# A change to a kernel

A Trainium2 kernel in raw Bass. Each change is traced through the code before it is run; then its result is given, and at the end why.

## The inputs

From the reference program:

~~~python
D_MODEL = 2048
BATCH = 1
SEQ = 256
DEPTH = 1
GLA_W = 3 * D_MODEL // 8
MLSTM_W = 3 * D_MODEL // 8
SGU_W = D_MODEL - GLA_W - MLSTM_W
GLA_HEADS = 4
GLA_DV = GLA_W // GLA_HEADS
GLA_DK = GLA_DV // 2
GLA_GATE_RANK = 16
GLA_GATE_TAU = 16.0
MLSTM_HEADS = 4
MLSTM_DV = MLSTM_W // MLSTM_HEADS
MLSTM_DK = MLSTM_DV // 2
CONV_WIDTH = 4
SGU_GROUPS = 4
SGU_CH = SGU_W // SGU_GROUPS
SGU_BLOCK = 128
REC_CHUNK = 64
D_FF = -(-8 * D_MODEL // 768) * 256
EPS = 1e-6
kernel_name = "hymba_style_gla_mlstm_gmlp_hybrid"
_drawn_inputs = setup_inputs
def setup_inputs(seed: int = 0) -> dict:
    key = jax.random.key(seed)
    ks = jax.random.split(key, 20)
    L, D = DEPTH, D_MODEL
    nrm = lambda k, shape, scale: jax.random.normal(k, shape, jnp.float32) * scale
    p = sum(_proj_sizes())
    gk = GLA_HEADS * GLA_DK
    mk = MLSTM_HEADS * MLSTM_DK
    return {
        "x": nrm(ks[0], (BATCH, SEQ, D), 1.0),
        "norm_mix": 1.0 + nrm(ks[1], (L, D), 0.1),
        "w_in": nrm(ks[2], (L, D, p), D ** -0.5),
        "gla_a2": nrm(ks[3], (L, GLA_GATE_RANK, gk), GLA_GATE_RANK ** -0.5),
        "gla_ab": nrm(ks[4], (L, gk), 0.1),
        "gla_norm": 1.0 + nrm(ks[5], (L, GLA_W), 0.1),
        "ml_conv": nrm(ks[6], (L, CONV_WIDTH, 2 * mk), CONV_WIDTH ** -0.5),
        "ml_ib": nrm(ks[7], (L, MLSTM_HEADS), 0.1),
        "ml_fb": 3.0 + 3.0 * jax.random.uniform(ks[8], (L, MLSTM_HEADS), jnp.float32),
        "ml_norm": 1.0 + nrm(ks[9], (L, MLSTM_W), 0.1),
        "sgu_ln_g": 1.0 + nrm(ks[10], (L, SGU_W), 0.1),
        "sgu_ln_b": nrm(ks[11], (L, SGU_W), 0.1),
        "sgu_w": nrm(ks[12], (L, SGU_GROUPS, SGU_BLOCK, SGU_BLOCK), SGU_BLOCK ** -0.5),
        "sgu_b": 1.0 + nrm(ks[13], (L, SGU_GROUPS, SGU_BLOCK), 0.1),
        "w_out": nrm(ks[14], (L, D, D), D ** -0.5),
        "norm_ffn": 1.0 + nrm(ks[15], (L, D), 0.1),
        "w_gu": nrm(ks[16], (L, D, 2 * D_FF), D ** -0.5),
        "w_down": nrm(ks[17], (L, D_FF, D), D_FF ** -0.5),
        "norm_final": 1.0 + nrm(ks[18], (D,), 0.1),
    }
def setup_inputs(seed=0):
    import zlib
    import numpy as np
    out = dict(_drawn_inputs(seed))
    spreads = {}
    factors = {'gla_ab': 3.929, 'ml_ib': 64.0, 'sgu_ln_b': 2.737}
    for name, (base, spread) in spreads.items():
        noise = np.random.default_rng([zlib.crc32(name.encode()), seed]).standard_normal(out[name].shape)
        drawn = base * np.exp(spread * noise) if base else spread * noise
        out[name] = __import__('jax').numpy.asarray(drawn.astype(out[name].dtype))
    for name, factor in factors.items():
        out[name] = (out[name] * factor).astype(out[name].dtype)
    return out
~~~

## The kernel

This version passes the check below. Parts that the changes do not touch are left out, as marked.

~~~python
from contextlib import ExitStack
import concourse.bass as bass
from concourse import mybir
F32 = mybir.dt.float32
F32R = mybir.dt.float32r
I8 = mybir.dt.int8
ALU = mybir.AluOpType
ACT = mybir.ActivationFunctionType
AX_X = mybir.AxisListType.X
P = 128
D = 2048
T = 256
NB = T // P
H = 4
DV = 192
DK = 96
AW = H * DV
CW = D - 2 * AW
RANK = 16
TAU = 16.0
FF = 5632
EPS = 1e-6
KC = D // P
FC = FF // P
GW = 512
UC = 2
R = 4
# ... lines 28 to 30 left out
MQ, MK, MV, MO, MI, MF = 2320, 2704, 3088, 3856, 4624, 4628
SU, SV = 4632, 5144
IN_GROUPS = [(GQ, GW, 0), (GW, GW, GW), (2048, 272, 2048), (1024, GW, 1024), (1536, GW, 1536),
             (MQ, GW, MQ), (MQ + GW, GW, MQ + GW), (MO + GW, 264, MO + GW),
             (SV, GW, 0), (SU, GW, MQ), (MQ + 1024, GW, MQ + 1024), (MO, GW, MO)]
TOKW = 4632
UPG = KC // UC
UPD = FC // UC
NG_IN, NG_OUT, NG_FF, NG_DN = len(IN_GROUPS), D // GW, FF // GW, D // GW
U_OUT = NG_IN * UPG
U_FF = U_OUT + NG_OUT * UPG
U_DN = U_FF + NG_FF * 2 * UPG
FF_SUMMED = 3
FF_ORDER = [("gate", 3, 0, 0), ("gate", 4, 1, 1), ("gate", 5, 2, 2), ("seven", 0, 3, 3), ("gate", 6, 5, 7), ("gate", 7, 6, 8),
            ("seven", 1, 7, 9), ("up", 3, 9, 13), ("seven", 2, 10, 14)] + [("up", k, 8 + k, 14 + k) for k in range(4, UPG)]
FF_SLOTS = 22
FF_BASE = U_FF + 2 * UPG - FF_SLOTS
SEVEN_END = {k: v + 4 for kind, k, _i, v in FF_ORDER if kind == "seven"}
FF_SLOT_OF = {i - R: i - R for i in range(R)}
# ... lines 50 to 53 left out
FF_SUMS_OF = {_i + d: 2 * _k + 2 for _kind, _k, _i, _v in FF_ORDER if _kind == "seven" for d in range(2)}
def lin(j, m, c=0):
    p, o = j
    return o * m + c if p is None else p * (2 * m) + (o * m + c)
def ring(j, v):
    return (v + 2 * ((j[1] - 1) % 2)) % R
V_DN = FF_BASE + FF_SLOTS * NG_FF
MIX_A, MIX_C, MIX_B = [0, 1, 2], [6, 7], [3, 4, 5]
LEVEL_AT, AT_O_A, AT_OT_A = 38, 70, 82
AT_IF, AT_RAW, AT_AM, AT_MB = 66, 74, 78, 87
CONV_AT = [79, 84, 88, 93]
AT_V, AT_U, AT_LN, AT_MIXED, AT_OT_C = 76, 87, (83, 85), 88, 93
AT_TANH, AT_SC, AT_O_B, AT_OT_B, AT_MO = 95, 96, 99, 103, 100
MIXED_A, MIXED_C, MIXED_B = 6, 10, 16
WARM, WARM_X, WARM_W = 5, 1, 4
X_PARTS = [(0, 256), (256, 256), (512, 512), (1024, 512), (1536, 512)]
X_AHEAD = {1: (1,), 2: (2,), 4: (3, 4)}
X_AT = {0: 0, 1: 1, 2: 2, 4: 3, 6: 4}
LAST = 3
OUT_ORDER = [(n, k) for n in (0, 1) for k in MIX_A + MIX_C] + [(n, k) for n in (0, 1) for k in MIX_B] \
    + [(n, k) for n in (2, 3) for k in range(UPG)]
OUT_DONE = [U_OUT + max(i for i, (m, _k) in enumerate(OUT_ORDER) if m == n) + 1 for n in range(NG_OUT)]
SUMMED = 9
def down_order():
    out, q, v = [], U_DN, V_DN
    odd = [1, 3, 5, 7, 9, 11, 13, 15, 17, 19]
    for half in range(2):
        lead = odd[:2] if half == 0 else []
        between = odd[len(lead):len(lead) + SUMMED - 1]
        rest = sorted(set(range(UPD)) - set(range(0, 2 * SUMMED, 2)) - set(lead) - set(between))
        groups = [("pair", k) for k in lead]
        for i in range(SUMMED):
            groups.append(("seven", 2 * i))
            if i < SUMMED - 1:
                groups.append(("pair", between[i]))
        alone = (2, LAST)[half]
        groups += [("pair", k) for k in rest[:-alone]]
        groups += [("left", k) for k in rest[-alone:]] + [("right", k) for k in rest[-alone:]]
        for kind, k in groups:
            out.append((kind, half, k, q, v))
            q += 2 if kind in ("pair", "seven") else 1
            v += {"pair": 2, "seven": 4}.get(kind, 1)
    return out, v
DOWN, V_END = down_order()
SLOT_OF = {}
for _kind, _half, _k, _q, _v in DOWN:
    SLOT_OF[_q] = _v
    if _kind in ("pair", "seven"):
        SLOT_OF[_q + 1] = _v + 1
SUMMED_AT = [_q for _kind, _half, _k, _q, _v in DOWN if _kind == "seven"]
SUMS_OF = {_q + d: 2 * n + 2 for n, _q in enumerate(SUMMED_AT) for d in range(2)}
LAST_SEVEN = [max(i for i, d in enumerate(DOWN) if d[0] == "seven" and d[1] == h) for h in range(2)]
FIRST_RIGHT = [i for i, d in enumerate(DOWN) if d[1] == 1][0]
SPLIT = [(0, 5), (5, 7), (7, SUMMED)]
SPLIT_AT = [1, 5, 9]
OUT_AT = [112, 116, 123]
OUT_T_AT = [111, 115, 122]
def hybrid_layer(nc, x, norm_mix, w_in, gla_a2, gla_ab, gla_norm, ml_conv, ml_ib, ml_fb, ml_norm,
                 sgu_ln_g, sgu_ln_b, sgu_w, sgu_b, w_out, norm_ffn, w_gu, w_down, norm_final, out):
    ctx = ExitStack()
    with ctx:
        def sb(name, shape, dt=F32, where=None, align=32):
            return (where or ctx).enter_context(nc.sbuf_tensor(name, shape, dt, align_bytes=align))
        sems = {}
        def sem(name):
            if name not in sems:
                sems[name] = ctx.enter_context(nc.semaphore(name))
            return sems[name]
        ident = sb("ident", [P, P])
        cols = sb("cols", [P, 36])
        stat = sb("stat", [P, 96])
        ss_x, ms_x, rs_x = stat[:, 0:2], stat[:, 2:4], stat[:, 4:6]
        ss_h, ms_h, rs_h = stat[:, 6:14], stat[:, 14:16], stat[:, 16:18]
        ss_f, ms_f, rs_f = stat[:, 22:30], stat[:, 30:32], stat[:, 32:34]
        ss_a, ms_a, rs_a = stat[:, 34:42], stat[:, 42:50], stat[:, 50:58]
        minus_half = stat[:, 58:66]
        bn_c = stat[:, 66:78]
        mv_c = stat[:, 78:82]
        rs_c = stat[:, 82:84]
        tot_h, tot_f = stat[:, 84:86], stat[:, 86:88]
        stat_b = sb("stat_b", [P, 80])
# ... lines 135 to 148 left out
        s_hi = sb("s_hi", [P, 10, 4, P], F32R)
        nf_row = sb("nf_row", [P, D])
        junk_f = sb("junk_f", [P, 2 * GW])
        resid = ExitStack()
        x1 = sb("x1", [P, NB, D], where=resid)
        resid.close()
        ff_sum = sb("ff_sum", [P, 2, UC, GW])
        ff_hi = sb("ff_hi", [P, UC, 4, P], F32R)
        ff_lo = sb("ff_lo", [P, UC, 4, P], F32R)
        x1_kept = nc.dram_tensor("x1_kept", (T, D), F32, kind="Internal").ap()
# ... lines 159 to 195 left out
        rowsB = mixT_rows[0:H + 32, P:P + DK]
        x1f = x1[:, :, :].rearrange("p b n -> p (b n)")
        gn_row, mn_row = x1f[:, 0:AW], x1f[:, AW:2 * AW]
        lng_row, lnb_row = x1f[:, 1536:2048], x1f[:, 2048:2560]
# ... lines 200 to 205 left out
        PAD = T + 4
        def a21(t, g0, g1):
            return t[:, 0:4 * SUMMED, :].rearrange("p (g c) t -> p g c t", c=4)[:, g0:g1, 0, P:2 * P]
        def summands(g0, g1):
            return ((s_hi[:, g0:g1, 0:2, :], s_lo[:, g0:g1, :, :], s_32[:, g0:g1, :, :]),
                    (s_hi[:, g0:g1, 2, :], a21(actT_hi, g0, g1), a21(actT_hi32, g0, g1)),
                    (s_hi[:, g0:g1, 3, :], a21(actT_lo, g0, g1), a21(actT_lo32, g0, g1)))
        third_hi, third_lo, third_32 = (t[:, FC - 4:FC - 2, :] for t in (actT_hi, actT_lo, actT_lo32))
        def gl_u(b):
            return tok[:, b, GG:GG + GW]
        def gl_v(b):
            return tok[:, b, GV:GV + GW]
# ... lines 218 to 221 left out
        acc = ctx.enter_context(nc.psum_tensor("acc", [P, 4, GW], F32))
        mx = ctx.enter_context(nc.psum_tensor("mx", [P, 4, GW], F32))
        loaded = [sem(f"w_loaded{s}") for s in range(R)]
        hi_ready, lo_ready, unit_used = sem("w_hi_ready"), sem("w_lo_ready"), sem("unit_used")
        def weights(w, row0, c0, width):
            return w[row0:row0 + UC * P, bass.ds(c0, width)].rearrange("(k p) n -> p k n", p=P)
        block = ctx.enter_context(nc.Block())
        @block.sync
        def _(sp):
            def load(w, u, slot, row0, c0, width, first=False):
                if not first:
                    sp.wait_ge(lo_ready, u - R + 1)
                sp.dma_start(raw[:, slot, 0:UC * width].rearrange("p (k n) -> p k n", k=UC),
                             weights(w, row0, c0, width)).then_inc(loaded[slot], 16)
            def load_x(b, part):
                c0, width = X_PARTS[part]
                sp.dma_start(xin[:, b, c0:c0 + width],
                             x[b * P:(b + 1) * P, c0:c0 + width]).then_inc(sem(f"x_loaded{b}{part}"), 16)
# ... lines 240 to 257 left out
            def load_ff(j, k, i, up):
                summed = FF_SUMS_OF.get(i - R)
                if summed is not None:
                    sp.wait_ge(sem("ff_w_sums"), (j - 1) * 2 * FF_SUMMED + summed)
                sp.wait_ge(lo_ready, j * FF_SLOTS + (FF_BASE + FF_SLOT_OF[i - R] + 1))
                sp.dma_start(raw[:, i % R, :].rearrange("p (k n) -> p k n", k=UC),
                             weights(w_gu, k * UC * P, j * GW + (FF if up else 0), GW)).then_inc(loaded[i % R], 16)
# ... lines 265 to 271 left out
            def load_down(n, k, q):
                if q - R in SUMS_OF:
                    sp.wait_ge(sem("w_sums"), SUMS_OF[q - R])
                sp.wait_ge(lo_ready, SLOT_OF.get(q - R, V_DN + q - R - U_DN) + 1)
                sp.dma_start(raw[:, q % R, :].rearrange("p (k n) -> p k n", k=UC),
                             weights(w_down, k * UC * P, n * GW, GW)).then_inc(loaded[q % R], 16)
# ... lines 278 to 283 left out
            def store(b, q):
                sp.dma_start(out[b * P:(b + 1) * P, q * GW:(q + 1) * GW],
                             x1[:, b, q * GW:(q + 1) * GW]).then_inc(sem("y_stored"), 16)
            for q in range(2):
                sp.wait_ge(sem("y0_by_dve"), q + 1)
# ... lines 289 to 300 left out
        def _(pool):
            chain = [0]
            def link(ins):
                chain[0] += 1
                ins.then_inc(sem("pool_chain"), 1)
                pool.wait_ge(sem("pool_chain"), chain[0])
            def rsqrt_mean(dst, tmp, total, n, eps, done):
                link(pool.tensor_scalar(tmp, total, 1.0 / n, eps, ALU.mult, ALU.add))
                pool.tensor_tensor(dst, tmp, minus_half[:, 0:dst.shape[1]], ALU.pow).then_inc(done, 1)
# ... lines 310 to 319 left out
            for dst, src in ((a2[:, :], gla_a2), (ib_fb[:, 0:1], ml_ib.rearrange("(h a) -> h a", a=1)),
                             (ib_fb[:, 1:2], ml_fb.rearrange("(h a) -> h a", a=1)),
                             (gn_row, gla_norm.partition_broadcast(P)), (mn_row, ml_norm.partition_broadcast(P)),
                             (lng_row, sgu_ln_g.partition_broadcast(P)), (lnb_row, sgu_ln_b.partition_broadcast(P))):
                pool.dma_start(dst, src).then_inc(sem("small_loaded"), 16)
            pool.memset(ones[:, :], 1.0).then_inc(sem("consts"), 1)
# ... lines 326 to 344 left out
            pool.wait_ge(sem("sguw_loaded"), 16)
            pool.affine_select(out=sguw, in_=sguw, compare_op=ALU.is_ge, fill=0.0, base=0,
                               pattern=[[0, H], [-1, P]], channel_multiplier=1).then_inc(sem("sguw_tril"), 1)
            pool.wait_ge(sem("gla_squared"), NB * H)
            rsqrt_mean(rs_a, ms_a, ss_a, DV, EPS, sem("rs_a_ready"))
            pool.wait_ge(sem("bn_ready"), NB)
            rsqrt_mean(rs_c, mv_c.rearrange("p (b k) -> p b k", b=NB)[:, :, 1],
                       mv_c.rearrange("p (b k) -> p b k", b=NB)[:, :, 1], 1, 4 * EPS, sem("rs_c_ready"))
            pool.wait_ge(sem("ml_exp"), 2)
            pool.affine_select(out=scA[:, :, 0:P], in_=scA[:, :, 0:P], compare_op=ALU.is_ge, fill=0.0, base=0,
                               pattern=[[0, H], [1, P]], channel_multiplier=-1).then_inc(sem("ml_causal"), 1)
            pool.affine_select(out=scB[:, :, :], in_=scB[:, :, :], compare_op=ALU.is_ge, fill=0.0, base=0,
                               pattern=[[0, H], [1, P]], channel_multiplier=-1).then_inc(sem("ml_causal"), 1)
            pool.wait_ge(sem("ms_b_ready"), 1)
            rsqrt_mean(rs_b, ms_b, ms_b, 1, EPS, sem("rs_b_ready"))
            pool.wait_ge(sem("mix_lo"), MIXED_B)
            for b in range(NB):
                pool.dma_start(x1[:, b, :], x[b * P:(b + 1) * P, :]).then_inc(sem("x_again"), 16)
            pool.wait_ge(sem("tot_h_ready"), 1)
            rsqrt_mean(rs_h, ms_h, tot_h, D, EPS, sem("rs_h_ready"))
            pool.wait_ge(sem("residual_added"), 2 * NG_OUT)
            for b in range(NB):
                pool.dma_start(x1_kept[b * P:(b + 1) * P, :], x1[:, b, :]).then_inc(sem("x1_stored"), 16)
            pool.wait_ge(unit_used, V_DN)
            pool.wait_ge(sem("gate_used"), 2 * NG_FF)
            pool.wait_ge(sem("up_folded"), 2 * (NG_FF - 1))
            pool.wait_ge(sem("x1_stored"), 16 * NB)
            for b in range(NB):
                pool.dma_start(x1[:, b, :], x1_kept[b * P:(b + 1) * P, :]).then_inc(sem("x1_back"), 16)
            pool.dma_start(nf_row[:, :], norm_final.partition_broadcast(P)).then_inc(sem("nf_loaded"), 16)
            for b in range(NB):
                pool.wait_ge(sem("ms_f_ready"), b + 1)
                pool.tensor_tensor(rs_f[:, b:b + 1], ms_f[:, b:b + 1], minus_half[:, 0:1], ALU.pow)\
                    .then_inc(sem("rs_f_ready"), 1)
        @block.scalar
        def _(act):
            act.dma_start(xin[:, 1, 0:X_PARTS[0][1]], x[P:2 * P, 0:X_PARTS[0][1]]).then_inc(sem("x_loaded10"), 16)
            act.wait_ge(sem("ident_ready"), 1)
            act.activation(stat[:, 88:89], ident[:, 0:1], ACT.Copy).then_inc(sem("table_warm"), 1)
            def high(u, slot, width, uses, fresh=False):
                act.wait_ge(loaded[slot], uses)
                if not fresh:
                    act.wait_ge(unit_used, u - R + 1)
                act.activation(w_hi[:, slot, 0:UC * width], raw[:, slot, 0:UC * width], ACT.Copy)\
                   .then_inc(hi_ready, 1)
            def transposed_high(bank, c, dst, scale, done):
                for i in range(2):
                    act.activation(dst[:, c + i, :], mx[:, bank, i * T:(i + 1) * T], ACT.Copy, scale=scale(c + i))\
                       .then_inc(done, 1)
            def mix_high(batch, bank, c):
                act.wait_ge(sem("mixT_psum"), batch + 1)
                transposed_high(bank, c, mixT_hi, lambda _c: 0.5, sem("mix_hi"))
            def evacuate(g):
                _c0, width, at = IN_GROUPS[g]
                act.wait_ge(unit_used, (g + 1) * UPG)
                if g == 0:
                    act.wait_ge(sem("rs_x_ready"), 1)
# ... lines 402 to 406 left out
                for b in range(NB):
                    act.activation(tok[:, b, at:at + width], acc[:, (g % 2) * 2 + b, 0:width], ACT.Copy,
                                   scale=rs_x[:, b:b + 1]).then_inc(sem("in_out"), 1)
            def softplus(buf, done):
                act.activation(buf, buf, ACT.Exp, scale=-1.0).then_inc(done, 1)
                act.wait_ge(done, 1)
                act.activation(buf, buf, ACT.Ln, bias=1.0).then_inc(done, 1)
            def squares(start, v0, ss, done):
                act.wait_ge(start, 1)
                for b in range(NB):
                    for h in range(H):
                        act.activation(tok[:, b, v0 + h * DV:v0 + (h + 1) * DV],
                                       mx[:, 2 * b + h // 2, (h % 2) * DV:(h % 2 + 1) * DV], ACT.Square,
                                       accum_out=ss[:, b * H + h:b * H + h + 1]).then_inc(done, 1)
            def out_squares(n):
                for b in range(NB):
                    act.wait_ge(sem("residual_added"), 2 * n + b + 1)
                    act.activation(scA[:, 0:2, :].rearrange("p h t -> p (h t)"), x1[:, b, n * GW:(n + 1) * GW],
                                   ACT.Square, accum_out=ss_h[:, b * NG_OUT + n:b * NG_OUT + n + 1])\
                       .then_inc(sem("h_squared"), 1)
                    act.wait_ge(sem("h_squared"), 2 * n + b + 1)
            def out_high(n):
                act.wait_ge(sem("x1T_psum"), n + 1)
                for i in range(2):
                    transposed_high((n % 2) * 2 + i, 4 * n + 2 * i, hT_hi, lambda c: cols[:, KC + c:KC + c + 1],
                                    sem("h2T_hi_ready"))
# ... lines 433 to 443 left out
            for u in range(UPG, U_FF):
# ... lines 445 to 493 left out
                if u == AT_TANH:
                    act.wait_ge(sem("ml_conv_done"), 8)
                    act.activation(gwork[:, 0:H * T], qTf, ACT.Tanh, scale=0.5).then_inc(sem("ml_tanh"), 1)
                    act.activation(gwork[:, H * T:2 * H * T], kTf, ACT.Tanh, scale=0.5).then_inc(sem("ml_tanh"), 1)
                for at, n_in, buf, col, name in ((AT_V, 18, gl_v, 0, "v"), (AT_U, 20, gl_u, MQ, "u")):
                    if u == at:
                        act.wait_ge(sem("in_out"), n_in)
                        act.wait_ge(sem("gla_squared"), NB * H)
# ... lines 502 to 506 left out
                    for b in range(NB):
                        if u == at + 3 + b:
                            act.wait_ge(sem(f"gelu_arg_{name}"), b + 1)
                            act.activation(buf(b), buf(b), ACT.Tanh, scale=GELU_C0).then_inc(sem(f"gelu_tanh_{name}"), 1)
# ... lines 511 to 532 left out
            def gate_silu(used, gates_read=None):
                act.wait_ge(unit_used, used)
                if gates_read is not None:
                    act.wait_ge(sem("act_ready"), gates_read)
                for b in range(NB):
                    act.activation(gate_s[:, b, :], acc[:, b, :], ACT.Silu, scale=rs_h[:, b:b + 1])\
                       .then_inc(sem("gate_used"), 1)
            def act_high(groups, c, kept=None):
                act.wait_ge(sem("actT_psum"), groups)
                act.activation(actT_hi[:, bass.ds(c, 4), :].rearrange("p c t -> p (c t)"),
                               mx[:, 0:2, :].rearrange("p k n -> p (k n)"), ACT.Copy).then_inc(sem("act_hi"), 1)
                if kept is not None:
                    act.activation(actT_lo32[:, bass.ds(kept, 1), P:2 * P].rearrange("p c t -> p (c t)"), mx[:, 0, P:2 * P],
                                   ACT.Copy).then_inc(sem("a21_kept"), 1)
# ... lines 547 to 562 left out
            def ff_high(j, i, v, c0=0):
                act.wait_ge(loaded[i % R], lin(j, 16 * 2 * UPG // R, 16 * ((U_FF + i) // R + 1)))
                act.wait_ge(unit_used, lin(j, FF_SLOTS, FF_BASE + v - R + 1))
                act.activation(w_hi[:, ring(j, v), c0:UC * GW], raw[:, i % R, c0:UC * GW], ACT.Copy).then_inc(hi_ready, 1)
            def ff_sum_high(j, d, v, made):
                act.wait_ge(sem("ff_w_sums"), lin(j, 2 * FF_SUMMED, made - 2 * FF_SUMMED))
                act.wait_ge(unit_used, lin(j, FF_SLOTS, FF_BASE + v - R + 1))
                act.activation(w_hi[:, ring(j, v), :], ff_sum[:, d, :, :].rearrange("p k n -> p (k n)"), ACT.Copy)\
                   .then_inc(hi_ready, 1)
            def gate_up(j, summed=True):
                for kind, k, i, v in FF_ORDER:
                    if kind == "up" and k == 7:
                        act.wait_ge(unit_used, lin(j, FF_SLOTS, FF_BASE + SEVEN_END[2]))
                        act.wait_ge(lo_ready, lin(j, FF_SLOTS, FF_BASE + SEVEN_END[2]))
                        act.activation(ff_sum[:, 0, 0, :], mx[:, 2, :], ACT.Copy).then_inc(sem("p1_kept"), 1)
# ... lines 578 to 592 left out
            def down_square(n, b):
                act.wait_ge(sem("residual_added"), 2 * NG_OUT + 2 * n + b + 1)
                act.activation(junk_f[:, 0:GW], x1[:, b, n * GW:(n + 1) * GW], ACT.Square,
                               accum_out=ss_f[:, b * NG_DN + n:b * NG_DN + n + 1]).then_inc(sem("f_squared"), 1)
                act.wait_ge(sem("f_squared"), 2 * n + b + 1)
            def down_squares(n):
                for b in range(NB):
                    down_square(n, b)
            def down_high(v, q, c0=0):
                act.wait_ge(loaded[q % R], 16 * (q // R + 1))
                act.wait_ge(unit_used, v - R + 1)
                act.activation(w_hi[:, v % R, c0:UC * GW], raw[:, q % R, c0:UC * GW], ACT.Copy).then_inc(hi_ready, 1)
            def sum_high(v, src, made):
                act.wait_ge(sem("w_sums"), made)
                act.wait_ge(unit_used, v - R + 1)
                act.activation(w_hi[:, v % R, :], src[:, :, :].rearrange("p k n -> p (k n)"), ACT.Copy).then_inc(hi_ready, 1)
            def summand_high(g0, g1):
                act.wait_ge(unit_used, V_DN)
                act.wait_ge(sem("act_lo"), NG_FF - 1)
                for hi, _lo, s in summands(g0, g1):
                    act.activation(hi, s, ACT.Copy).then_inc(sem("s_hi_ready"), 1)
# ... lines 614 to 631 left out
            def scaled(b, q, done):
                y = x1[:, b, q * GW:(q + 1) * GW]
                act.activation(y, y, ACT.Copy, scale=rs_f[:, b:b + 1]).then_inc(done, 1)
# ... lines 635 to 643 left out
            act.wait_ge(sem("y1_by_act"), 2)
            act.dma_start(out[P:2 * P, 3 * GW:4 * GW], x1[:, 1, 3 * GW:4 * GW]).then_inc(sem("y_stored"), 16)
        @block.vector
        def _(dve):
            chain = [0]
            def step(ins):
                chain[0] += 1
                ins.then_inc(sem("dve_chain"), 1)
            def settle():
                dve.wait_ge(sem("dve_chain"), chain[0])
            def low(u, slot, width):
                dve.wait_ge(hi_ready, u + 1)
                dve.tensor_tensor(w_lo[:, slot, 0:UC * width], raw[:, slot, 0:UC * width],
                                  w_hi[:, slot, 0:UC * width].bitcast(F32), ALU.subtract).then_inc(lo_ready, 1)
            def transposed_low(bank, c, hi, lo, scale, done):
                for i in range(2):
                    dve.scalar_tensor_tensor(out=lo[:, c + i, :], in0=mx[:, bank, i * T:(i + 1) * T], scalar=scale(c + i),
                                             in1=hi[:, c + i, :].bitcast(F32), op0=ALU.mult, op1=ALU.subtract)\
                       .then_inc(done, 1)
            def mix_low(batch, bank, c):
                dve.wait_ge(sem("mix_hi"), 2 * (batch + 1))
                transposed_low(bank, c, mixT_hi, mixT_lo, lambda _c: 0.5, sem("mix_lo"))
# ... lines 666 to 671 left out
            def gla_logsig():
                dve.wait_ge(sem("gla_pre_psum"), 1)
                dve.wait_ge(sem("rowsT_read"), 2)
                for h in range(H):
                    step(dve.tensor_scalar(cum[:, h, :], mx[0:DK, 2 + h // 2, (h % 2) * T:(h % 2 + 1) * T],
                                           cols96[:, h:h + 1], None, ALU.add))
                settle()
                step(dve.tensor_scalar(g_tmp, cumf, 0.0, None, ALU.min))
                settle()
                dve.scalar_tensor_tensor(out=g_dif, in0=g_tmp, scalar=-2.0, in1=cumf, op0=ALU.mult, op1=ALU.add)\
                   .then_inc(sem("gla_abs"), 1)
            def gla_cumulate():
                dve.wait_ge(sem("gla_sp"), 2)
                dve.wait_ge(sem("consts"), 5)
                step(dve.tensor_tensor(g_tmp, g_tmp, g_dif, ALU.subtract))
                settle()
                for h in range(H):
                    step(dve.tensor_tensor_scan(cum[:, h, :], ones[0:DK, :], g_tmp[:, h * T:(h + 1) * T], 0.0,
                                                ALU.mult, ALU.add))
                settle()
# ... lines 692 to 704 left out
            def gla_products(i):
                half = P >> i
                dve.wait_ge(sem("gla_decay"), i + 1)
                if i > 0:
                    dve.wait_ge(sem("gla_lev_psum"), i + 1)
                d, q, k, g = (t.rearrange("p (n a r) -> p n a r", a=2, r=half) for t in (g_dif, qTf, kTf, g_k))
                dve.tensor_tensor(g_q.rearrange("p (n r) -> p n r", r=half), q[:, :, 1, :], d[:, :, 1, :], ALU.mult)\
                   .then_inc(sem("gla_prod"), 1)
                dve.tensor_tensor(g[:, :, 0, :], k[:, :, 0, :], d[:, :, 0, :], ALU.mult).then_inc(sem("gla_prod"), 1)
# ... lines 714 to 726 left out
            def out_add(n):
                dve.wait_ge(unit_used, OUT_DONE[n])
                dve.wait_ge(sem("x_again"), 16 * NB)
                for b in range(NB):
                    dst = x1[:, b, n * GW:(n + 1) * GW]
                    dve.tensor_tensor(dst, acc[:, 2 * (n % 2) + b, :], dst, ALU.add).then_inc(sem("residual_added"), 1)
            def out_low(n):
                for i in range(2):
                    dve.wait_ge(sem("h2T_hi_ready"), 4 * n + 2 * i + 2)
                    transposed_low((n % 2) * 2 + i, 4 * n + 2 * i, hT_hi, hT_lo, lambda c: cols[:, KC + c:KC + c + 1],
                                   sem("h2T_lo_ready"))
# ... lines 738 to 943 left out
            def up_part(b):
                return up_s[:, b, :]
            def activate_folded(groups, used):
                for b in range(NB):
# ... lines 948 to 950 left out
                    else:
                        dve.wait_ge(unit_used, used)
                    dve.tensor_tensor(up_part(b), acc[:, 2 + b, :], up_part(b), ALU.add).then_inc(sem("up_whole"), 1)
                    if b == 0:
# ... lines 955 to 960 left out
            def activate(used, gates_done):
                dve.wait_ge(unit_used, used)
                dve.wait_ge(sem("gate_used"), gates_done)
                for b in range(NB):
                    dve.scalar_tensor_tensor(out=act_tok[:, b, :], in0=acc[:, 2 + b, :], scalar=rs_h[:, b:b + 1],
                                             in1=gate_s[:, b, :], op0=ALU.mult, op1=ALU.mult)\
                       .then_inc(sem("act_ready"), 1)
            def act_low(groups, c):
                dve.wait_ge(sem("act_hi"), groups)
                d = bass.ds(c, 4)
                dve.tensor_tensor(actT_lo[:, d, :].rearrange("p c t -> p (c t)"), mx[:, 0:2, :].rearrange("p k n -> p (k n)"),
                                  actT_hi[:, d, :].rearrange("p c t -> p (c t)").bitcast(F32), ALU.subtract)\
                   .then_inc(sem("act_lo"), 1)
# ... lines 974 to 1026 left out
            def ff_summands_low():
                dve.wait_ge(sem("ff_hi_ready"), 1)
                flat = ff_hi[:, :, :, :].rearrange("p k s n -> p (k s n)").bitcast(F32)
                dve.tensor_tensor(ff_lo[:, :, :, :].rearrange("p k s n -> p (k s n)"),
                                  ff_sum[:, 1, :, :].rearrange("p k n -> p (k n)"), flat, ALU.subtract)\
                   .then_inc(sem("ff_lo_ready"), 1)
                dve.wait_ge(sem("ff_hi_ready"), 2)
                dve.tensor_tensor(third_lo.rearrange("p c t -> p (c t)"), third_32.rearrange("p c t -> p (c t)"),
                                  third_hi.rearrange("p c t -> p (c t)").bitcast(F32), ALU.subtract)\
                   .then_inc(sem("ff_lo_ready"), 1)
# ... lines 1037 to 1052 left out
            def ff_low(j, i, v, c0=0):
                dve.wait_ge(hi_ready, lin(j, FF_SLOTS, FF_BASE + v + 1))
                dve.tensor_tensor(w_lo[:, ring(j, v), c0:UC * GW], raw[:, i % R, c0:UC * GW],
                                  w_hi[:, ring(j, v), c0:UC * GW].bitcast(F32), ALU.subtract).then_inc(lo_ready, 1)
            def ff_sum_low(j, d, v):
                dve.wait_ge(hi_ready, lin(j, FF_SLOTS, FF_BASE + v + 1))
                dve.tensor_tensor(w_lo[:, ring(j, v), :], ff_sum[:, d, :, :].rearrange("p k n -> p (k n)"),
                                  w_hi[:, ring(j, v), :].bitcast(F32), ALU.subtract).then_inc(lo_ready, 1)
# ... lines 1061 to 1074 left out
            def ff_last_sums(j, i, k):
                a, b = i % R, (i + 1) % R
                dve.wait_ge(sem("ff_w_sums"), lin(j, 2 * FF_SUMMED, 2 * (k - FF_SUMMED) + 1))
                dve.tensor_tensor(ff_sum[:, 1, 0, :], raw[:, b, GW:2 * GW], ff_sum[:, 0, 0, :], ALU.subtract)\
                   .then_inc(sem("ff_t2"), 1)
                dve.wait_ge(sem("ff_t2"), lin(j, FF_SUMMED, k - FF_SUMMED + 1))
                dve.tensor_tensor(ff_sum[:, 1, 1, :], raw[:, a, GW:2 * GW], ff_sum[:, 1, 0, :], ALU.subtract)\
                   .then_inc(sem("ff_w_sums"), 1)
            p1, t6, t7 = (ff_sum[:, i // 2, i % 2, :] for i in range(3))
            def fold_gate(j):
                dve.wait_ge(unit_used, lin(j, FF_SLOTS, FF_BASE + SEVEN_END[2]))
                dve.wait_ge(sem("p1_kept"), lin(j, 1))
                dve.tensor_tensor(t6, mx[:, 3, :], p1, ALU.add).then_inc(sem("t6_made"), 1)
                dve.tensor_tensor(acc[:, 0, :], acc[:, 0, :], p1, ALU.add).then_inc(sem("gate_folded"), 1)
                dve.wait_ge(sem("t6_made"), lin(j, 1))
                dve.tensor_tensor(t7, mx[:, 1, :], t6, ALU.add).then_inc(sem("t7_made"), 1)
                dve.wait_ge(sem("t7_made"), lin(j, 1))
                dve.tensor_tensor(acc[:, 1, :], acc[:, 1, :], t7, ALU.add).then_inc(sem("gate_folded"), 1)
            def fold_up(j):
                dve.wait_ge(sem("act_ready"), lin(j, 2))
                dve.tensor_tensor(up_part(0), mx[:, 0, :], t6, ALU.add).then_inc(sem("up_folded"), 1)
                dve.tensor_tensor(up_part(1), mx[:, 0, :], t7, ALU.add).then_inc(sem("up_folded"), 1)
# ... lines 1097 to 1107 left out
                    if kind == "seven":
                        ff_low(j, i + 1, v + 1, GW)
                        ff_last_sums(j, i, k)
                        ff_sum_low(j, 0, v + 2)
                        ff_sum_low(j, 1, v + 3)
                    if kind == "gate" and k == 4:
                        if opening:
                            activate(FF_SLOTS + FF_BASE, 2)
                        else:
                            activate_folded(lin(j, 1, -1), lin(j, FF_SLOTS, FF_BASE))
                    if kind == "up" and k == 7:
                        fold_up(j)
            first_gate_up()
            gate_up((None, 1), True)
            with dve.Fori(1, NG_FF // 2) as p:
                gate_up((p, 0))
                gate_up((p, 1))
            gate_up((None, NG_FF - 1), summed=False)
            def down_add(n, b, used):
                if n == NG_DN - 1 and b == 0:
                    dve.wait_ge(sem("last_block0"), 1)
                else:
                    dve.wait_ge(unit_used, used)
                dst = x1[:, b, n * GW:(n + 1) * GW]
                dve.tensor_tensor(dst, acc[:, 2 * (n % 2) + b, :], dst, ALU.add).then_inc(sem("residual_added"), 1)
            def norm_row(n, b):
                dve.wait_ge(sem("f_squared"), 2 * n + b + 1)
                dve.wait_ge(sem("nf_loaded"), 16)
                y = x1[:, b, n * GW:(n + 1) * GW]
                dve.scalar_tensor_tensor(out=y, in0=y, scalar=float(D) ** 0.5, in1=nf_row[:, n * GW:(n + 1) * GW],
                                         op0=ALU.mult, op1=ALU.mult).then_inc(sem("nf_times"), 1)
            def down_low(v, q, c0=0):
                dve.wait_ge(hi_ready, v + 1)
                dve.tensor_tensor(w_lo[:, v % R, c0:UC * GW], raw[:, q % R, c0:UC * GW],
                                  w_hi[:, v % R, c0:UC * GW].bitcast(F32), ALU.subtract).then_inc(lo_ready, 1)
            def sum_low(v, src):
                dve.wait_ge(hi_ready, v + 1)
                dve.tensor_tensor(w_lo[:, v % R, :], src[:, :, :].rearrange("p k n -> p (k n)"),
                                  w_hi[:, v % R, :].bitcast(F32), ALU.subtract).then_inc(lo_ready, 1)
            def weight_sums(q, made, earlier):
                a = q % R
                if earlier is None:
                    dve.wait_ge(sem("act_ready"), 2 * NG_FF)
                else:
                    dve.wait_ge(lo_ready, earlier + 4)
                dve.wait_ge(loaded[a], 16 * (q // R + 1))
                dve.wait_ge(loaded[a + 1], 16 * (q // R + 1))
                dve.tensor_tensor(gate_s[:, :, :], raw[:, a + 1, :].rearrange("p (k n) -> p k n", k=UC),
                                  raw[:, a:a + 2, 0:GW], ALU.subtract).then_inc(sem("w_sums"), 1)
            def last_sums(q, made):
                a = q % R
                dve.wait_ge(sem("actT_psum"), NG_FF)
                dve.wait_ge(sem("w_sums"), made - 1)
                step(dve.tensor_tensor(act_tok[:, 0, :], raw[:, a + 1, GW:2 * GW], gate_s[:, 0, :], ALU.subtract))
                settle()
                dve.tensor_tensor(act_tok[:, 1, :], raw[:, a, GW:2 * GW], act_tok[:, 0, :], ALU.subtract)\
                   .then_inc(sem("w_sums"), 1)
            def summand_low(batch):
                for i, (hi, lo, s) in enumerate(summands(*SPLIT[batch])):
                    dve.wait_ge(sem("s_hi_ready"), 3 * batch + i + 1)
                    dve.tensor_tensor(lo, s, hi.bitcast(F32), ALU.subtract).then_inc(sem("s_lo_ready"), 1)
            def folded_parts(half):
                x = [[x1[:, b, (2 * half + i) * GW:(2 * half + i + 1) * GW] for i in range(2)] for b in range(NB)]
                return x, gate_s[:, 0, :], gate_s[:, 1, :]
            def fold_banks(half, used):
                p1, p5, p6, p7 = (mx[:, i, :] for i in range(4))
                x, t6, t7 = folded_parts(half)
                dve.wait_ge(unit_used, used)
                dve.wait_ge(sem("x1_back"), 16 * NB)
                step(dve.tensor_copy(t6, p6))
                step(dve.tensor_tensor(x[0][0], p1, x[0][0], ALU.add))
                step(dve.tensor_tensor(x[0][1], p5, x[0][1], ALU.add))
                step(dve.tensor_tensor(x[1][1], p5, x[1][1], ALU.add))
                settle()
                step(dve.tensor_tensor(t6, p1, t6, ALU.add))
                settle()
                dve.tensor_tensor(t7, p7, t6, ALU.add).then_inc(sem("folded"), 1)
            def fold_sums(half):
                x, t6, t7 = folded_parts(half)
                dve.wait_ge(sem("folded"), half + 1)
                step(dve.tensor_tensor(x[0][1], x[0][1], t6, ALU.add))
                step(dve.tensor_tensor(x[1][0], x[1][0], t7, ALU.add))
                step(dve.tensor_tensor(x[1][1], x[1][1], t7, ALU.add))
                settle()
            sevens, earlier = 0, None
            for i, (kind, half, k, q, v) in enumerate(DOWN):
                if kind == "seven":
                    sevens += 1
                    if sevens > 1:
                        weight_sums(q, 2 * sevens, earlier)
                    earlier = v
                down_low(v, q)
                if kind == "pair":
                    if i == 1:
                        activate_folded(NG_FF - 1, V_DN)
                    down_low(v + 1, q + 1)
                if kind == "seven":
# ... lines 1205 to 1235 left out
            for b in range(NB):
# ... lines 1237 to 1244 left out
                for q in range(2):
                    y = x1[:, b, q * GW:(q + 1) * GW]
                    dve.tensor_scalar(y, y, rs_f[:, b:b + 1], None, ALU.mult).then_inc(sem(f"y{b}_by_dve"), 1)
        @block.tensor
        def _(pe):
            def transpose(dst, src, n):
                return pe.transpose(dst, src, ident[0:n, 0:n])
            def unit_block(b, slot, width, hi, lo, c, bank, first, last):
                for i in range(UC):
                    o = acc[:, bank + b, 0:width]
                    tb = slice(b * P, (b + 1) * P)
                    wh, wl = (w[:, slot, i * width:(i + 1) * width] for w in (w_hi, w_lo))
                    pe.matmul(o, hi[:, c + i, tb], wh, start=first and i == 0, stop=False)
                    pe.matmul(o, hi[:, c + i, tb], wl, start=False, stop=False)
                    ins = pe.matmul(o, lo[:, c + i, tb], wh, start=False, stop=last and i == UC - 1)
                return ins
            def unit(u, slot, *rest):
                pe.wait_ge(lo_ready, u + 1)
                for b in range(NB):
                    ins = unit_block(b, slot, *rest)
                ins.then_inc(unit_used, 1)
            def opening_unit(u):
                slot, tbs = u % R, [slice(b * P, (b + 1) * P) for b in range(NB)]
# ... lines 1268 to 1282 left out
                for i in range(UC):
                    c = UC * u + i
                    for b, tb in enumerate(tbs):
                        ins = pe.matmul(acc[:, b, :], hT_hi[:, c, tb], w_lo[:, slot, i * GW:(i + 1) * GW],
                                        start=False, stop=c == KC - 1)
                ins.then_inc(unit_used, 1)
            pe.wait_ge(sem("ident_ready"), 1)
            def x_transposed(b):
                if b >= 4:
                    pe.wait_ge(sem("hT_lo_ready"), 2 * (b - 3))
                for t in range(NB):
                    if b in X_AT:
                        pe.wait_ge(sem(f"x_loaded{t}{X_AT[b]}"), 16)
                    for i in range(2):
                        c = 2 * b + i
                        ins = transpose(mx[:, b % 4, i * T + t * P:i * T + (t + 1) * P], xin[:, t, c * P:(c + 1) * P], P)
                ins.then_inc(sem("xT_psum"), 1)
            def keep_warm(n):
                for _ in range(n):
                    pe.matmul(acc[:, 3, 0:P], ident[:, :], ident[:, :], start=True, stop=True)
# ... lines 1303 to 1308 left out
            def heads_transposed(q0, k0, done):
                for s, c0 in enumerate((q0, k0)):
                    for h in range(H):
                        for b in range(NB):
                            ins = transpose(mx[0:DK, 2 * s + h // 2, (h % 2) * T + b * P:(h % 2) * T + (b + 1) * P],
                                            tok[:, b, c0 + h * DK:c0 + (h + 1) * DK], P)
                ins.then_inc(done, 1)
            def scores(q, k, bank):
                for b in range(NB):
                    for h in range(H):
                        at = slice(h * T + b * P, h * T + (b + 1) * P)
                        ins = pe.matmul(mx[:, bank + b, h * P:(h + 1) * P], k[:, at], q[:, at], start=True, stop=True)
                return ins
            def attend(v0, with_den):
# ... lines 1323 to 1334 left out
            def mixed_transposed(banks, columns):
                for bank, c0 in zip(banks, columns):
                    for i in range(2):
                        for b in range(NB):
                            ins = transpose(mx[:, bank, i * T + b * P:i * T + (b + 1) * P],
                                            tok[:, b, c0 + i * P:c0 + (i + 1) * P], P)
                    ins.then_inc(sem("mixT_psum"), 1)
            def x1_transposed(n):
                pe.wait_ge(sem("residual_added"), 2 * (n + 1))
                if n < 2:
                    pe.wait_ge(sem("mix_lo"), MIXED_B)
                else:
                    pe.wait_ge(sem("h2T_lo_ready"), 4 * (n - 1))
                for i in range(4):
                    for b in range(NB):
                        c = 4 * n + i
                        ins = transpose(mx[:, (n % 2) * 2 + i // 2, (i % 2) * T + b * P:(i % 2) * T + (b + 1) * P],
                                        x1[:, b, c * P:(c + 1) * P], P)
                ins.then_inc(sem("x1T_psum"), 1)
            for u in range(U_FF):
# ... lines 1355 to 1490 left out
            def act_transposed(ready, banks_read=None):
                pe.wait_ge(sem("act_ready"), ready)
                if banks_read is not None:
                    pe.wait_ge(sem("act_lo"), banks_read)
                for i in range(4):
                    for b in range(NB):
                        ins = transpose(mx[:, i // 2, (i % 2) * T + b * P:(i % 2) * T + (b + 1) * P],
                                        act_tok[:, b, i * P:(i + 1) * P], P)
                ins.then_inc(sem("actT_psum"), 1)
            def first_gate_up():
                for k in range(2 * UPG):
                    if k == 0:
                        pe.wait_ge(sem("residual_added"), 2 * (NG_OUT - 1))
                    if k == UPG:
                        pe.wait_ge(sem("residual_added"), 2 * NG_OUT)
                    if k < UPG:
                        pe.wait_ge(sem("h2T_lo_ready"), UC * (k + 1))
                    unit(U_FF + k, k % R, GW, hT_hi, hT_lo, UC * (k % UPG), 2 * (k // UPG), k % UPG == 0, k % UPG == UPG - 1)
                    if k == 2:
                        x1_transposed(NG_OUT - 1)
            def ff_product(o, a, w, first, last):
                pe.matmul(o, a[0], w[0], start=first, stop=False)
                pe.matmul(o, a[0], w[1], start=False, stop=False)
                return pe.matmul(o, a[1], w[0], start=False, stop=last)
            def ff_seven(j, k, v):
                def w(d, i):
                    return tuple(t[:, ring(j, v + d), i * GW:(i + 1) * GW] for t in (w_hi, w_lo))
# ... lines 1518 to 1526 left out
                ff_product(mx[:, 2, :], a11, w(0, 0), first, last)
                ff_product(acc[:, 0, :], a12_, w(0, 1), False, last).then_inc(unit_used, 1)
                pe.wait_ge(lo_ready, lin(j, FF_SLOTS, FF_BASE + v + 2))
                ff_product(acc[:, 2, :], s4, w(1, 1), first, False).then_inc(unit_used, 1)
                pe.wait_ge(lo_ready, lin(j, FF_SLOTS, FF_BASE + v + 3))
                if k == 0:
                    pe.wait_ge(sem("act_lo"), lin(j, 1))
                ff_product(mx[:, 0, :], s1, w(2, 0), first, last)
                ff_product(mx[:, 1, :], s3, w(2, 1), first, last).then_inc(unit_used, 1)
                pe.wait_ge(lo_ready, lin(j, FF_SLOTS, FF_BASE + v + 4))
                ff_product(mx[:, 3, :], s2, w(3, 0), first, last)
                ff_product(acc[:, 1, :], a22_, w(3, 1), False, last).then_inc(unit_used, 1)
            def ff_unit(j, k, v, up):
                pe.wait_ge(lo_ready, lin(j, FF_SLOTS, FF_BASE + v + 1))
                for b in range(NB):
                    for c in range(UC):
                        a = [t[:, UC * k + c, b * P:(b + 1) * P] for t in (hT_hi, hT_lo)]
                        w = [t[:, ring(j, v), c * GW:(c + 1) * GW] for t in (w_hi, w_lo)]
                        ins = ff_product(acc[:, 2 * up + b, :], a, w, (not up or b == 1) and k == FF_SUMMED and c == 0,
                                         up and k == UPG - 1 and c == UC - 1)
                    if up and k == UPG - 1 and b == 0:
                        ins.then_inc(sem("up_block0"), 1)
                ins.then_inc(unit_used, 1)
            def gate_up(j, opening=False):
                for kind, k, _i, v in FF_ORDER:
                    if v == 0:
                        pe.wait_ge(sem("gate_used"), lin(j, 2))
                    if kind == "seven":
                        if opening and k == 0:
                            pe.wait_ge(sem("ff_lo_ready"), 2)
                        ff_seven(j, k, v)
                    else:
                        ff_unit(j, k, v, kind == "up")
                    if v == 0:
                        act_transposed(lin(j, 2), None if opening else lin(j, 1, -1))
# ... lines 1562 to 1568 left out
            def product(bank, a, w, half, last):
                first = (half, bank) not in opened
                opened.add((half, bank))
                o = (acc if bank < 4 else mx)[:, bank % 4, :]
                pe.matmul(o, a[0], w[0], start=first, stop=False)
                pe.matmul(o, a[0], w[1], start=False, stop=False)
                return pe.matmul(o, a[1], w[0], start=False, stop=last)
            def down_unit(v, k, half, right, last):
                pe.wait_ge(lo_ready, v + 1)
                for b in range(NB):
                    for i in range(UC):
                        a = [t[:, UC * k + i, b * P:(b + 1) * P] for t in (actT_hi, actT_lo)]
                        w = [t[:, v % R, i * GW:(i + 1) * GW] for t in (w_hi, w_lo)]
                        ins = product(2 * right + b, a, w, half, last and i == UC - 1)
                ins.then_inc(unit_used, 1)
            def down_seven(v, k, half, last, first):
                g = k // 2
# ... lines 1586 to 1589 left out
                def w(slot, i):
                    return w_hi[:, slot % R, i * GW:(i + 1) * GW], w_lo[:, slot % R, i * GW:(i + 1) * GW]
# ... lines 1592 to 1598 left out
                if first and half == 1:
                    pe.wait_ge(sem("residual_added"), 2 * NG_OUT + 1)
                product(0, a12_, w(v, 1), half, False).then_inc(unit_used, 1)
                pe.wait_ge(lo_ready, v + 2)
                if first and half == 1:
                    pe.wait_ge(sem("residual_added"), 2 * NG_OUT + 3)
                product(2, s4, w(v + 1, 1), half, False).then_inc(unit_used, 1)
                pe.wait_ge(lo_ready, v + 3)
                product(5, s1, w(v + 2, 0), half, last)
                product(7, s3, w(v + 2, 1), half, last).then_inc(unit_used, 1)
                pe.wait_ge(lo_ready, v + 4)
                product(6, s2, w(v + 3, 0), half, last)
                product(1, a22_, w(v + 3, 1), half, False).then_inc(unit_used, 1)
            pe.wait_ge(sem("act_lo"), NG_FF - 1)
            pe.wait_ge(sem("gate_used"), 2 * NG_FF)
# ... lines 1614 to 1631 left out
            for b in range(NB):
                for k in range(UPD - LAST, UPD):
# ... lines 1634 to 1637 left out
                    if b == 1:
                        ins.then_inc(unit_used, 1)
                if b == 0:
                    ins.then_inc(sem("last_block0"), 1)
_INS = ['x', 'norm_mix', 'w_in', 'gla_a2', 'gla_ab', 'gla_norm', 'ml_conv', 'ml_ib', 'ml_fb', 'ml_norm',
        'sgu_ln_g', 'sgu_ln_b', 'sgu_w', 'sgu_b', 'w_out', 'norm_ffn', 'w_gu', 'w_down', 'norm_final']
def kernel(**inputs):
# ... lines 1645 to 1649 left out
    for name in _INS:
# ... lines 1651 to 1654 left out
        args.append(nc.dram_tensor(f"in_{name}", a.shape, mybir.dt.from_np(a.dtype), kind="ExternalInput").ap())
    out = nc.dram_tensor("y", (T, D), F32, kind="ExternalOutput").ap()
# ... lines 1657 to 1660 left out
~~~

## The check

Each version is built for the chip and then run in the instruction-level simulator with its race detector on. The run must end, and the outputs must be finite and agree with the reference within bounds. A version can fail by a data race, a semaphore race, a deadlock, NaN or inf, wrong values, a read of memory that it has not written, or a refusal by the build. The simulator fills memory that was never written with NaN and refuses most reads of bytes that still belong to an earlier tile.

## Change 1, to the kernel above

~~~diff
--- before.py
+++ after.py
@@ -104,6 +104,7 @@
 SUMS_OF = {_q + d: 2 * n + 2 for n, _q in enumerate(SUMMED_AT) for d in range(2)}
 LAST_SEVEN = [max(i for i, d in enumerate(DOWN) if d[0] == "seven" and d[1] == h) for h in range(2)]
 FIRST_RIGHT = [i for i, d in enumerate(DOWN) if d[1] == 1][0]
+BACK_AT = [V_DN + at for at in (17, 29, 67, 77, 87, 97)]
 SPLIT = [(0, 5), (5, 7), (7, SUMMED)]
 SPLIT_AT = [1, 5, 9]
 OUT_AT = [112, 116, 123]
@@ -369,9 +370,15 @@
             pool.wait_ge(sem("gate_used"), 2 * NG_FF)
             pool.wait_ge(sem("up_folded"), 2 * (NG_FF - 1))
             pool.wait_ge(sem("x1_stored"), 16 * NB)
-            for b in range(NB):
-                pool.dma_start(x1[:, b, :], x1_kept[b * P:(b + 1) * P, :]).then_inc(sem("x1_back"), 16)
-            pool.dma_start(nf_row[:, :], norm_final.partition_broadcast(P)).then_inc(sem("nf_loaded"), 16)
+            for h in range(2):
+                for b in range(NB):
+                    pool.wait_ge(unit_used, BACK_AT[2 * h + b])
+                    pool.dma_start(x1[:, b, h * 2 * GW:(h + 1) * 2 * GW],
+                                   x1_kept[b * P:(b + 1) * P, h * 2 * GW:(h + 1) * 2 * GW]).then_inc(sem("x1_back"), 16)
+            for n in range(2):
+                pool.wait_ge(unit_used, BACK_AT[4 + n])
+                pool.dma_start(nf_row[:, n * 2 * GW:(n + 1) * 2 * GW],
+                               norm_final[n * 2 * GW:(n + 1) * 2 * GW].partition_broadcast(P)).then_inc(sem("nf_loaded"), 16)
             for b in range(NB):
                 pool.wait_ge(sem("ms_f_ready"), b + 1)
                 pool.tensor_tensor(rs_f[:, b:b + 1], ms_f[:, b:b + 1], minus_half[:, 0:1], ALU.pow)\
@@ -1132,7 +1139,7 @@
                 dve.tensor_tensor(dst, acc[:, 2 * (n % 2) + b, :], dst, ALU.add).then_inc(sem("residual_added"), 1)
             def norm_row(n, b):
                 dve.wait_ge(sem("f_squared"), 2 * n + b + 1)
-                dve.wait_ge(sem("nf_loaded"), 16)
+                dve.wait_ge(sem("nf_loaded"), 16 * (n // 2 + 1))
                 y = x1[:, b, n * GW:(n + 1) * GW]
                 dve.scalar_tensor_tensor(out=y, in0=y, scalar=float(D) ** 0.5, in1=nf_row[:, n * GW:(n + 1) * GW],
                                          op0=ALU.mult, op1=ALU.mult).then_inc(sem("nf_times"), 1)
@@ -1173,7 +1180,7 @@
                 p1, p5, p6, p7 = (mx[:, i, :] for i in range(4))
                 x, t6, t7 = folded_parts(half)
                 dve.wait_ge(unit_used, used)
-                dve.wait_ge(sem("x1_back"), 16 * NB)
+                dve.wait_ge(sem("x1_back"), 16 * NB * (half + 1))
                 step(dve.tensor_copy(t6, p6))
                 step(dve.tensor_tensor(x[0][0], p1, x[0][0], ALU.add))
                 step(dve.tensor_tensor(x[0][1], p5, x[0][1], ALU.add))
~~~

### Trace

1. The diff, in order.
 - `BACK_AT` is a new list, `V_DN` plus 17, 29, 67, 77, 87, 97.
 - Pool: the two reloads of `x1` from `x1_kept` become four half-row DMAs on `x1_back`, each behind a `unit_used` wait. The one load of `nf_row` becomes two halves on `nf_loaded`, behind waits at 87 and 97.
 - `norm_row`: the wait on `nf_loaded` becomes `16 * (n // 2 + 1)`.
 - `fold_banks`: the wait on `x1_back` becomes `16 * NB * (half + 1)`.

2. Schedule numbers are needed first. `UPD` is 44 // 2 = 22.
 - Half 0 has two lead pairs (4 values of v), nine sevens (36), eight pairs between (16), `rest` = 18, 20, 21 with one pair (2), two lefts and two rights (4). The sum is 62.
 - Half 1 has nine sevens (36), eight pairs (16), `rest` = 17 to 21 with two pairs (4), three lefts and three rights (6). The sum is 62.
 - So half 1 opens at `V_DN + 62`, its sevens end at 62 + 52 = 114, and the total is 124. Every value in `BACK_AT` is reachable.

3. Do the new DMAs address the right bytes? For h = 0, columns 0:1024 of `x1[:, b, :]` and of `x1_kept`; for h = 1, columns 1024:2048. The four cover both rows of blocks once. `norm_final[0:1024]` and `[1024:2048]` broadcast to the matching halves of `nf_row`. The shapes are [128, 1024] on both sides, and HBM to SBUF from Pool is an ordinary DMA. Legal.

4. Could a reload hit live bytes? `resid.close()` follows the allocation of `x1`, then `ff_sum` (8 KiB), `ff_hi` (4 KiB) and `ff_lo` (4 KiB) are allocated, so they can share the 16 KiB of `x1`. The old waits on `unit_used` V_DN, `gate_used`, `up_folded` and `x1_stored` remain in front of all four DMAs. The new DMAs only start later, so those users are behind them. While h = 1 loads, half 0 work touches columns 0:1024 only, because `folded_parts(half)` picks columns `(2 * half + i) * GW`. Disjoint.

5. Can the half 0 wait `x1_back >= 32` be met by the wrong DMAs? Transfers 0 and 1 are issued at 17 and 29. Transfer 2 needs `unit_used` at 67. The Trainium skill's DMA page says two DMAs in flight on one semaphore can mix their engine completions, so an intermediate total does not name one DMA. Here, however, the first seven of half 1 holds `pe.wait_ge(sem("residual_added"), 2 * NG_OUT + 1)` before its first increment, at v = 62. That increment of `residual_added` is made by `down_add(0, 0)` on Vector. `down_add` adds into `x1`, whose printed reload wait is in `fold_banks(0, ...)`; the call lines are left out, but an add ahead of that wait would read unreloaded `x1`. Hence `unit_used` at 67 implies that the wait of 32 has passed. Transfers 2 and 3 cannot contribute to it. This closes on the `residual_added` wait.

6. Does `fold_banks` deadlock? The half 0 sevens end at 4 + 52 = 56, well past 29, so Pool's issue does not depend on units after the fold. For half 1 the wait is 64, the full total; its last DMA goes at 77 and the sevens end at 114. The call positions are unseen, but the folded banks 4 to 7 are complete only there. Closed.

7. Pool order: the `unit_used` waits rise monotonically, and the final `ms_f_ready` waits come after them. `ms_f_ready` needs the last squares, beyond 97. No Pool instruction that earlier units need stands behind these waits in the printed lines.

8. Can the wait of 16 on `nf_loaded` be met by the wrong DMA? Values: the first half adds 16 after unit 87, the second adds 16 after unit 97, total 32. `norm_row` for n = 0, 1 waits for 16; for n = 2, 3 it waits for 32. Between the two Pool DMAs stands only `pool.wait_ge(unit_used, BACK_AT[5])`, a wait on TensorE's progress, not on `nf_loaded`. Nothing printed makes unit 97 wait for the first nf DMA. Both can be in flight. On SWDGE each of 16 engines adds 1, so 16 can be made of, say, 10 from the first and 6 from the second. The skill states exactly that hazard and that completion within one queue is not ordered.

9. Is there a guard like that in step 5? One would exist only if `norm_row(0..1, b)` on Vector preceded a `low` that unit 96 needs, since TensorE waits on `lo_ready`. The calls to `norm_row` lie in omitted lines, so this cannot be settled. Their allowed place is narrow. Before the lows of unit 86 the wait would stop Vector, then TensorE, then Pool at 87: a deadlock. After the lows of unit 96 both loads can be outstanding: a semaphore race. Only all four calls between, about groups 8 to 11 of half 1, would be clean.

10. Before the change one DMA served any position, so the old code put no such restriction on `norm_row`. A place near the end of half 1, past 97, fits loads issued at 87 and 97 ahead of use.

11. Weighing: the `x1_back` split is closed by `residual_added`. The `nf_loaded` split has no printed ordering for its first wait. The forecast is a semaphore race there, with a deadlock as the lesser possibility if the rows come early, and a pass only if the unseen calls sit in the narrow window.

Verdict before the run: it fails with a semaphore race (chance of passing: 39 in 100).

### Result

The version failed with a semaphore race.

~~~text
SemaphoreRace: DVE (I-4475) waits for semaphore $152 nf_loaded >= 16, which can be met by Pool (I-1070) (incremented it to 16) and also by Pool (I-1072) (incremented it to 32): on hardware the wait may pass after either.
~~~

## Trying a fix

Step 8 found this fault. I-4475 is the wait of 16 in `norm_row`; I-1070 and I-1072 are the two loads on `nf_loaded`. Each half needs its own count, waited for by the rows that read it. The split of `x1_back` stays, by step 5.

~~~diff
--- before.py
+++ after.py
@@ -379,5 +379,5 @@
                 pool.wait_ge(unit_used, BACK_AT[4 + n])
                 pool.dma_start(nf_row[:, n * 2 * GW:(n + 1) * 2 * GW],
-                               norm_final[n * 2 * GW:(n + 1) * 2 * GW].partition_broadcast(P)).then_inc(sem("nf_loaded"), 16)
+                               norm_final[n * 2 * GW:(n + 1) * 2 * GW].partition_broadcast(P)).then_inc(sem(f"nf_loaded{n}"), 16)
             for b in range(NB):
                 pool.wait_ge(sem("ms_f_ready"), b + 1)
@@ -1140,5 +1140,5 @@
             def norm_row(n, b):
                 dve.wait_ge(sem("f_squared"), 2 * n + b + 1)
-                dve.wait_ge(sem("nf_loaded"), 16 * (n // 2 + 1))
+                dve.wait_ge(sem(f"nf_loaded{n // 2}"), 16)
                 y = x1[:, b, n * GW:(n + 1) * GW]
                 dve.scalar_tensor_tensor(out=y, in0=y, scalar=float(D) ** 0.5, in1=nf_row[:, n * GW:(n + 1) * GW],
~~~

Each semaphore now has one DMA and reaches 16 only through it, so no other load can meet the wait. One more semaphore is taken. The message shows I-1072 not ordered behind the wait, which speaks against `norm_row` blocking Pool's progress to 97. The remaining risks are a left-out use of `nf_loaded` and a fault on `x1_back` that this one hid; both seem small. Chance of passing: 90 in 100.

The patched version passed the check.

The pass confirms that the fault was the wait of 16 for the first half of `nf_row`, which the load of the second half could also meet; the patched version was not run on a chip. It also bears out step 5: `x1_back` kept its shared count and passed. The patch cures the fault, since each `norm_row` wait now takes the full count of its own load, and it gives up no overlap and no part of the change.

## Why change 1 failed

For DMA increments such as these, a wait below the total is sound only where the increments it does not count are ordered after the wait or after those it does. The message reports a wait for which neither holds: the second load can meet it too. Before the change one DMA made the whole count. By the Trainium skill's DMA page, engines finish independently, so on a chip the wait could pass with part of the first half of `nf_row` unlanded; how likely that is after ten units was not run.

The trace in hindsight. Step 8 decided it, with the right pair and mechanism. Step 9 is false in "Only all four calls between, about groups 8 to 11 of half 1, would be clean": the first of the four calls in that window would be enough, because Vector runs its waits in program order: the lows of unit 96, and with them the second load, would stand behind that wait, and the three later waits would already be met as far as the first load goes. The window itself is counted right: v = 87 to 96 falls in half 1 at offsets 25 to 34 from 62, which with seven and pair alternating at 4 and 2 is groups 8 to 11, counted from 0. Steps 5, 6 and 9 leaned on left-out calls. The first result settles that the reported `norm_row` wait is not ordered before the second load. The pass of the patched version, which keeps the shared `x1_back`, agrees with the closures in steps 5 and 6.

To carry over. When one DMA load is split into several that share a semaphore, check each wait below the total: the later DMA must be ordered behind that wait or behind the increments it counts, otherwise its increments can meet it.
